# A change to a kernel

A Trainium2 kernel in raw Bass. Each change is traced through the code before it is run; then its result is given, and at the end why.

## The inputs

From the reference program:

~~~python
D_MODEL = 1024
BATCH = 1
SEQ = 512
DEPTH = 1
GRID_W = 64
CTX_LEN = 256
D_MIX = D_MODEL
GLA_WIDTH = D_MIX // 2
POOL_WIDTH = D_MIX - GLA_WIDTH
GLA_HEADS = 4
GLA_DV = GLA_WIDTH // GLA_HEADS
GLA_DK = GLA_DV // 2
GLA_QK = GLA_HEADS * GLA_DK
GATE_RANK = 16
GATE_NORMALIZER = 16.0
GLA_CHUNK = 64
POOL_GROUPS = 4
POOL_GC = POOL_WIDTH // POOL_GROUPS
POOL_WINDOWS = (2, 4, 8, 16)
N_EXPERTS = 32
TOP_K = 4
D_FF = D_MODEL
SWIGLU_LIMIT = 7.0
SWIGLU_ALPHA = 1.702
EXPERT_BLOCK = 128
N_MOD = 6
EPS = 1e-6
D_IN = 2 * GLA_QK + 2 * GLA_WIDTH + 2 * GATE_RANK + POOL_WIDTH
SPLIT_POINTS = (GLA_QK, 2 * GLA_QK, 2 * GLA_QK + GLA_WIDTH, 2 * GLA_QK + 2 * GLA_WIDTH,
                2 * GLA_QK + 2 * GLA_WIDTH + GATE_RANK, 2 * GLA_QK + 2 * GLA_WIDTH + 2 * GATE_RANK)
DEPTH_2 = 2
PLE_DIM = 256
ROPE_THETA = 10000.0
NORM_EPS = 1e-6
Q_BLOCK = 128
RET_WIDTH = D_MODEL // 2
RET_HEADS = 8
RET_HEAD_DIM = RET_WIDTH // RET_HEADS
RET_CHUNK = 128
S5_GROUP = 16
S5_STATE = 64
def setup_inputs(seed=0):
    out = dict(first_inputs(seed))
    for name, value in second_inputs(seed + 1).items():
        if name != "x":
            out[name + "_2"] = value
    return out
def setup_inputs(seed=0):
    import zlib
    import numpy as np
    out = dict(_drawn_inputs(seed))
    spreads = {}
    factors = {'gla_norm_w': 4.098, 'b_gu': 5.493, 'b_down': 6.488, 'diff_lambda_q1_2': 6.033}
    for name, (base, spread) in spreads.items():
        noise = np.random.default_rng([zlib.crc32(name.encode()), seed]).standard_normal(out[name].shape)
        drawn = base * np.exp(spread * noise) if base else spread * noise
        out[name] = __import__('jax').numpy.asarray(drawn.astype(out[name].dtype))
    for name, factor in factors.items():
        out[name] = (out[name] * factor).astype(out[name].dtype)
    return out
~~~

## The kernel

This version passes the check below. Parts that the changes do not touch are left out, as marked.

~~~python
import numpy as np
import concourse.bass as bass
from concourse import mybir
F32 = mybir.dt.float32
F32R = mybir.dt.float32r
BF16 = mybir.dt.bfloat16
I32 = mybir.dt.int32
U32 = mybir.dt.uint32
ALU = mybir.AluOpType
ACT = mybir.ActivationFunctionType
AX = mybir.AxisListType
EPS = 1e-6
NRING = 18
SLOT = 1024
NUNIT = 4
UNIT = 1024
ARENA = 24064
NBLK = 47
STOP = None
LAMBDA_INIT = 0.8 - 0.6 * float(np.exp(-0.3))
TWO_PI = 2.0 * float(np.pi)
def const_tables():
# ... lines 23 to 32 left out
    out["iota"] = np.tile(np.arange(128, dtype=f), (128, 1))
    out["tok"] = (p[:, None] + 128 * np.arange(4)[None, :]).astype(f)
    out["pmod"] = np.tile((p % 32).astype(f)[:, None], (1, 4))
# ... lines 36 to 83 left out
def table_offsets():
    t = const_tables()
    at, out = 0, {}
# ... lines 87 to 90 left out
class Queue:
# ... lines 92 to 97 left out
    def wait(self, *toks):
        for sem, val in toks:
            if val > self.seen.get(sem, 0):
                self.seen[sem] = val
                self.ops.append((0, sem, val))
    def do(self, fn, *toks, inc=True, chain=True):
        self.wait(*toks)
        if self.chained and chain:
            self.wait(self.now)
        if inc:
            self.n += 1
        self.ops.append((1, fn, inc))
        return self.now
    def dma(self, sem, counts, fn, *toks):
        self.wait(*toks)
        counts[sem] = counts.get(sem, 0) + 16
        self.ops.append((2, fn, sem))
# ... lines 115 to 130 left out
def build(nc, ins, out):
    TOFF, _ = table_offsets()
# ... lines 133 to 135 left out
    KC = sb("KC", [128, 256])
    COLS = sb("COLS", [128, 160])
    MOD = sb("MOD", [128, 96])
    SM = sb("SM", [128, 256])
    BPT = sb("BPT", [128, 1536])
    base = (nc.sbuf_base + 31) // 32 * 32
    ar = nc.alloc_sbuf_tensor_at("arena", [128, ARENA], F32, offset=base)
# ... lines 143 to 146 left out
    PB = [nc.alloc_psum_tensor(f"pb{i}", [128, 512], F32) for i in range(8)]
    hm_d = nc.dram_tensor("hm_scratch", (512, 1024), F32).ap()
    y_d = nc.dram_tensor("y_scratch", (NBLK * 128, 1024), F32).ap()
    ident = KC[:, 0:128]
    ones = KC[:, 128:256]
    def sem(name):
        return nc.alloc_semaphore(name)
    V = Queue(sem("s_dve"), True)
    A = Queue(sem("s_act"), True)
    G = Queue(sem("s_pool"), True)
    P = Queue(sem("s_pe"), False)
    S = Queue(sem("s_sp"), False)
# ... lines 159 to 163 left out
    def load(q, name, dst, src, *toks):
        if name not in s_small:
            s_small[name] = sem("s_" + name)
        return q.dma(s_small[name], counts, lambda e: e.dma_start(dst, src), *toks)
    def a(lo, n, shape=None):
        v = ar[:, lo:lo + n]
        if shape is not None:
            v = v.rearrange("p (a b) -> p a b", b=shape)
        return v
    def barrier():
        toks = [q.now for q in QS]
        for q in QS:
            q.wait(*[t for t in toks if t[1]])
# ... lines 177 to 187 left out
    class Stream:
# ... lines 189 to 220 left out
        def fetch(self):
            for w in self.pieces[self.raws:]:
# ... lines 223 to 229 left out
                w.tok = self.S.dma(sem_, self.counts, lambda e, d=dst, s_=src: e.dma_start(d, s_()), *old.free)
                self.raws += 1
        def convert(self):
            self.fetch()
            while self.conv_ok():
                u = self.units[self.conv_n]
                wait = [self.units[u.i - NUNIT].free] if u.i >= NUNIT else []
# ... lines 237 to 241 left out
                t = self.A.do(lambda e, h=h, raw=raw: e.activation(h, raw, ACT.Copy), u.w.tok, *wait, chain=False)
# ... lines 243 to 279 left out
    bfree = [[] for _ in range(8)]
    turn = [0]
    inuse = []
    jobs, slow = [], []
    def bank(held=()):
        while True:
            b = turn[0] % 8
            turn[0] += 1
            if b not in held and b not in inuse:
                return b
    def step():
        for some in (jobs, slow):
            while some:
                for _ in some[0]:
                    return
                some.pop(0)
    def finish_jobs():
        while jobs:
            step()
    def wsrc(w, rows, lo, n):
        return w[:, lo:lo + n].rearrange("(j p) n -> p j n", p=128)
    def mm(outp, lhsT, rhs, start, stop, *toks, inc=False):
        return P.do(lambda e: e.matmul(outp, lhsT, rhs, start=start, stop=stop, skip_group_check=True),
                    *toks, inc=inc)
    def tp(outp, in_, *toks, inc=False):
        k = in_.shape[0]
        return P.do(lambda e: e.transpose(outp, in_, ident[0:k, 0:k]), *toks, inc=inc)
    def vtt(o, x, y, op, *toks, q=None):
        return (q or V).do(lambda e: e.tensor_tensor(o, x, y, op), *toks)
    def vts(o, x, s1, s2, op0, op1, *toks, q=None):
        if op1 is None:
            return (q or V).do(lambda e: e.tensor_scalar(o, x, s1, None, op0), *toks)
        return (q or V).do(lambda e: e.tensor_scalar(o, x, s1, s2, op0, op1), *toks)
    def stt(o, x, s, y, op0, op1, *toks):
        return V.do(lambda e: e.scalar_tensor_tensor(out=o, in0=x, scalar=s, in1=y, op0=op0, op1=op1), *toks)
    def act(o, x, f, *toks, bias=None, scale=None, accum=None):
        kw = {}
        if bias is not None:
            kw["bias"] = bias
        if scale is not None:
            kw["scale"] = scale
        if accum is not None:
            kw["accum_out"] = accum
        return A.do(lambda e: e.activation(o, x, f, **kw), *toks)
    def copy(q, o, x, *toks):
        if q is A:
            return act(o, x, ACT.Copy, *toks)
        return q.do(lambda e: e.tensor_copy(o, x), *toks)
# ... lines 328 to 336 left out
    def dense(widths, x_fn, kt, evac, *toks, mode="fm", ntile=4, held=(), n=512):
        for c, width in enumerate(widths):
            nt = (width // 128) if mode == "fm" else ntile
            banks = [bank(held) for _ in range(nt)]
            inuse.extend(banks)
            k0 = 0
            while k0 < kt:
                u = W.unit()
                assert u.n == width, (u.n, width)
                g = u.kt
                last = k0 + g == kt
                for m in range(nt):
                    b = banks[m]
                    for k in range(g):
                        kk = k0 + k
                        st = kk == 0
                        tk = ([u.tok] if m == 0 and k == 0 else []) + (bfree[b] if st else [])
                        xt_ = []
                        if mode == "fm":
                            x = x_fn(kk)
                            t = mm3(PB[b][:, 0:n], (u.h[:, k, m * 128:(m + 1) * 128], u.l[:, k, m * 128:(m + 1) * 128]),
                                    x[0:2], st, last and k == g - 1, *tk, *toks, *x[2:], inc=(k == g - 1))
                        else:
                            x = x_fn(kk, m)
                            t = mm3(PB[b][:, 0:width], x[0:2], (u.h[:, k, :], u.l[:, k, :]), st,
                                    last and k == g - 1, *tk, *toks, *x[2:], inc=(k == g - 1))
                    if last:
                        evac(c, m, b, t)
                k0 += g
                W.done(u, P.now)
                if not last:
                    step()
            for b in banks:
                inuse.remove(b)
            step()
    def norm_stat(src, nk, T, sq, r, scale, *toks, mat=None, b=None):
        b = bank() if b is None else b
        m_ = ones if mat is None else mat
        pt = [None, None]
        for k in range(nk):
            w = [pt[k % 2]] if pt[k % 2] else []
            t = act(sq[k % 2][:, 0:T], src(k), ACT.Square, *w, *toks)
            pt[k % 2] = mm(PB[b][:, 0:T], m_, sq[k % 2][:, 0:T], k == 0, k == nk - 1, t,
                           *(bfree[b] if k == 0 else []), inc=True)
        t = vts(r, PB[b][:, 0:T], scale, EPS, ALU.mult, ALU.add, pt[(nk - 1) % 2], *toks)
        bfree[b] = [t]
        t = act(r, r, ACT.Sqrt, t)
        t = V.do(lambda e: e.reciprocal(r, r), t)
        return t
    def norm_apply(src, dst, nk, r_, gain, shift, *toks):
        for k in range(nk):
            t = stt(dst(k), src(k), gain(k), r_, ALU.mult, ALU.mult, *toks)
            if shift is not None:
                act(dst(k), dst(k), ACT.Identity, t, bias=shift(k))
# ... lines 391 to 411 left out
    def hk(k):
        return H[:, k * 512:(k + 1) * 512]
    I = ins
# ... lines 415 to 448 left out
    at = 0
# ... lines 450 to 473 left out
    at = 0
# ... lines 475 to 483 left out
        for t_ in range(4):
            t = tp(PB[b][:, t_ * 128:(t_ + 1) * 128], xt[:, t_, k * 128:(k + 1) * 128], tx, *bfree[b], inc=t_ == 3)
        q = V
        bfree[b] = [copy(q, hk(k), PB[b][:, :], t)]
    for k in range(8):
        b = bank()
        for t_ in range(2):
            t = tp(PB[b][:, t_ * 128:(t_ + 1) * 128], ct[:, t_, k * 128:(k + 1) * 128], tc, *bfree[b], inc=t_ == 1)
        q = V
        bfree[b] = [copy(q, HC[:, k, :], PB[b][:, 0:256], t)]
# ... lines 494 to 498 left out
    bfree[b] = [t_cols]
    barrier()
# ... lines 501 to 507 left out
    t_rx = norm_stat(hk, 8, 512, sq, rx, 1.0 / 1024)
    t_rc = norm_stat(lambda k: HC[:, k, :], 8, 256, sq, rc, 1.0 / 1024)
    mcol = MOD[:, :].rearrange("p (j s) -> p j s", s=2)
    tmod = [None, None]
    def ada(c, mr):
        b = bank()
        inuse.append(b)
        for k in range(8):
# ... lines 516 to 518 left out
            t = mm(PB[b][0:2, :], cc[:, k, :], wv[:, k % 2, :], k == 0, k == 7, w.tok, t_cc, *bfree[b], inc=k % 2 == 1)
# ... lines 520 to 523 left out
        inuse.remove(b)
        t = copy(A, mr, PB[b][0:2, :], t, *([tmod[0]] if tmod[0] else []))
        bfree[b] = [t]
        yield
        b = bank()
        for j in range(4):
            t = tp(PB[b][:, 2 * j:2 * j + 2], mr[:, j * 128:(j + 1) * 128], t, *bfree[b], inc=j == 3)
# ... lines 531 to 534 left out
        bfree[b] = [t]
        yield
    for c in range(4):
        jobs.append(ada(c, ar[0:2, 1024:1536]))
    finish_jobs()
    def M(i, k, s=0):
        return mcol[:, i * 8 + k, s:s + 1]
    gm = SM[:, 32:64].rearrange("p (a k) -> p a k", k=8)
    for s in range(2):
        vts(gm[:, s, :], mcol[:, 8:16, s], 1.0, None, ALU.add, None)
# ... lines 545 to 547 left out
    for k in range(8):
        tnx += norm_split(lambda _, k=k: hk(k), lambda _, k=k: HNh[:, k, 0:512], lambda _, k=k: HNl[:, k, 0:512], 1, rx,
                          lambda _, k=k: gm[:, 0, k:k + 1], lambda _, k=k: M(0, k, 0), ntmp, t_rx, V.now)
        tnc += norm_split(lambda _, k=k: HC[:, k, :], lambda _, k=k: HNh[:, k, 512:768],
                          lambda _, k=k: HNl[:, k, 512:768], 1, rc, lambda _, k=k: gm[:, 1, k:k + 1],
                          lambda _, k=k: M(0, k, 1), ntmp[1:], t_rc, V.now)
    ZB = a(23040, 1024)
    tz = G.do(lambda e: e.memset(ZB, 0.0))
    t_zero = load(G, "zero", y_d[4096:NBLK * 128, :].rearrange("(b p) d -> p b d", p=128),
# ... lines 557 to 560 left out
    MX = a(2560, 4096, 512)
    PT = a(4608, 2048, 512)
    VT = a(6656, 3072, 512)
    RX = ar[0:32, 9728:10496]
# ... lines 565 to 569 left out
    for u_ in range(4):
        u = W.unit()
        for m in range(4):
            for k in range(2):
                kk = 2 * u_ + k
                l_ = (u.h[:, k, m * 128:(m + 1) * 128], u.l[:, k, m * 128:(m + 1) * 128])
                t = mm3(PB[banks[m]][:, :], l_, xh(kk), kk == 0, kk == 7, u.tok, tnx[kk], *bfree[banks[m]], inc=k == 1)
# ... lines 577 to 583 left out
        W.done(u, P.now)
    for m in range(6):
        b = banks[m]
        dst = QX[:, m, :] if m < 2 else KX[:, m - 2, 0:512] if m < 4 else KX[:, m - 4, 512:768]
        bfree[b] = [copy(V if m % 2 else A, dst, PB[b][:, 0:dst.shape[-1]], P.now)]
    dense([512], xtok, 8,
          lambda c, m, b, t: bfree.__setitem__(b, [copy(V if m % 2 else A, VT[:, m, :], PB[b][:, :], t)]),
          mode="tm", ntile=6)
    dense([512], xh, 8,
          lambda c, m, b, t: bfree.__setitem__(b, [act(GX[:, m, :], PB[b][:, :], ACT.Silu, t)]))
    u = W.unit()
    for lo, n in ((0, 512), (512, 256)):
        b = bank()
        for k in range(8):
            t = mm3(PB[b][:, 0:n], (u.h[:, k, :], u.l[:, k, :]), (HNh[:, k, lo:lo + n], HNl[:, k, lo:lo + n]), k == 0,
                    k == 7, u.tok, *bfree[b], inc=k == 7)
        bfree[b] = [copy(V, RX[:, lo:lo + n], PB[b][0:32, 0:n], t)]
    W.done(u, P.now)
    dense([512], xtok, 8,
          lambda c, m, b, t: bfree.__setitem__(b, [copy(V if m % 2 else A, PT[:, m, :], PB[b][:, :], t)]),
          mode="tm", ntile=4)
    barrier()
    wp = a(18688, 512, 128)
    tw = load(A, "wpool", wp, I["w_pool"][0].rearrange("g c d -> c g d"))
    pl = a(10496, 2048, 512)
    for g in range(4):
        b = bank()
        for j in range(4):
# ... lines 612 to 614 left out
            t = mm(PB[b][:, :], PT[:, j, g * 128:(g + 1) * 128], pv[:, j % 2, :], j == 0, j == 3, w.tok, *bfree[b],
# ... lines 616 to 618 left out
        bfree[b] = [copy(A, pl[:, g, :], PB[b][:, :], t)]
    for g in range(4):
        b = bank()
        t = mm(PB[b][:, :], wp[:, g, :], pl[:, g, :], True, True, A.now, tw, *bfree[b], inc=True)
        bfree[b] = [vts(MX[:, 4 + g, :], PB[b][:, :], C("pscale", g), None, ALU.mult, None, t)]
    barrier()
    for c in range(4, 12):
        slow.append(ada(c, ar[0:2, 22272:22784]))
    BC = a(10496, 3072, 768)
    E1 = a(13568, 3072, 768)
    wg = ar[0:32, 16640:17152]
    tz = V.do(lambda e: e.memset(wg, 0.0))
    load(A, "wgk", wg[0:16, 0:256], I["w_gk_f"][0], tz)
    tg = load(A, "wgk", wg[16:32, 256:512], I["w_gk_b"][0])
    smask = a(17152, 768)
    tsm = load(A, "scan", smask, I["tabs"][:, TOFF["scan"][0]:TOFF["scan"][0] + 768])
    for c4 in range(4):
        for lo, n in ((0, 512), (512, 256)):
            b = bank()
            t = mm(PB[b][:, 0:n], wg[:, c4 * 128:(c4 + 1) * 128], RX[:, lo:lo + n], True, True, tg, *bfree[b], inc=True)
            t = vts(BC[:, c4, lo:lo + n], PB[b][:, 0:n], C("bgk", c4), None, ALU.add, None, t)
            bfree[b] = [t]
            act(E1[:, c4, lo:lo + n], BC[:, c4, lo:lo + n], ACT.Abs, t)
            step()
# ... lines 643 to 651 left out
        V.do(lambda e, s=src, d=dst: e.tensor_tensor_scan(d, smask, s, 0.0, ALU.mult, ALU.add), tsm)
    BC = E1
    barrier()
    AB = [a(10496, 512), a(11008, 512)]
    mk = a(11520, 1024, 512)
    tm1 = load(A, "mask", mk[:, 0, :], I["tabs"][:, TOFF["maskf"][0]:TOFF["maskf"][0] + 512])
    tm1 = load(A, "mask", mk[:, 1, :], I["tabs"][:, TOFF["maskb"][0]:TOFF["maskb"][0] + 512])
    dec = a(12544, 12)
    X0 = 16640
    KU = a(X0, 768)
    KUT = a(X0 + 768, 768, 128)
    ST = a(X0 + 1536, 2048, 256)
    QM, KM, QB = a(X0 + 3584, 512), a(X0 + 4096, 512), a(X0 + 4608, 512)
# ... lines 665 to 667 left out
    for ht in range(2):
        OB = [bank(), bank()]
        held = ()
        inuse.extend(OB)
        for d in range(2):
            barrier()
            step()
# ... lines 675 to 679 left out
            t1 = act(KU, KU, ACT.Exp, t, scale=1.0 / 16)
# ... lines 681 to 684 left out
            t2 = act(KM, QM, ACT.Exp, t, scale=-1.0 / 16)
            t3 = act(QM, QM, ACT.Exp, scale=1.0 / 16)
            t4 = act(QB, BC[:, cb, 0:512], ACT.Exp, scale=1.0 / 16)
            tku = vtt(KU, KU, KX[:, ht, :], ALU.mult, t1)
            tkm = vtt(KM, KM, KX[:, ht, 0:512], ALU.mult, t2)
            tqm = stt(QM, QM, 0.125, QX[:, ht, :], ALU.mult, ALU.mult, t3)
            tqb = stt(QB, QB, 0.125, QX[:, ht, :], ALU.mult, ALU.mult, t4)
            for j0, nj in ((0, 4), (4, 2)):
                b = bank(held)
                for j in range(nj):
                    t = tp(PB[b][:, j * 128:(j + 1) * 128], KU[:, (j0 + j) * 128:(j0 + j + 1) * 128], tku, *bfree[b],
# ... lines 696 to 699 left out
            step()
            for hl in range(2):
                b = bank(held)
                ps = slice(hl * 64, hl * 64 + 64)
                for j in range(4):
                    js = slice(j * 128, (j + 1) * 128)
                    t = mm(PB[b][:, js], KM[ps, js], QM[ps, js], j == 0, j == 3, tqm, tkm, *bfree[b], inc=j == 3)
# ... lines 707 to 710 left out
                for j in range(4):
                    js = slice(j * 128, (j + 1) * 128)
                    h4 = 2 * ht + hl
                    mm(PB[OB[hl]][:, js], VT[:, j, h4 * 128:(h4 + 1) * 128], AB[hl][:, js],
# ... lines 715 to 718 left out
            for i, n in enumerate(order):
                if i % 4 == 0:
                    ub = [bank(held), bank(held)]
                    for i2 in range(i, min(i + 4, len(order))):
# ... lines 723 to 726 left out
                        mm(PB[b][:, q2 * 256:q2 * 256 + 256], KUT[hh, n2 // 2, :],
                           VT[hh, n2 // 2, ht * 256:(ht + 1) * 256], q2 == 0, True, tkt, *bfree[b], inc=True)
                    tu = P.now
# ... lines 730 to 738 left out
                if i % 4 == 3:
                    step()
            ts = V.now
            for hl in range(2):
                ps = slice(hl * 64, hl * 64 + 64)
                for n in range(8):
                    ns = slice(n * 64, (n + 1) * 64)
                    t = mm(PB[OB[hl]][:, ns], ST[ps, n, hl * 128:(hl + 1) * 128], QB[ps, ns], False,
                           d == 1 and n == 7, ts, tqb, inc=n == 7)
        barrier()
        for b in OB:
            inuse.remove(b)
        held = tuple(OB)
        for hl in range(2):
            h4 = 2 * ht + hl
            ob = PB[OB[hl]][:, :]
            t = norm_stat(lambda k: ob, 1, 512, sqo, ro, 1.0 / 128, b=bank(held))
# ... lines 756 to 758 left out
    while slow:
        step()
    barrier()
    stat = {}
    def square(k, t):
        if k == 0:
            stat["b"], stat["pt"] = bank(), {}
            inuse.append(stat["b"])
        b, pt = stat["b"], stat["pt"]
        sq_ = a(21504 + (k % 2) * 512, 512)
        t = act(sq_, hk(k), ACT.Square, t, *([pt[k % 2]] if k >= 2 else []))
        yield
        for m in range(4):
# ... lines 772 to 777 stand in the diff
            if gcol is None:
                t = vtt(hk(kk), PB[b][:, :], hk(kk), ALU.add, t)
            else:
                t = stt(hk(kk), PB[b][:, :], gcol(kk), hk(kk), ALU.mult, ALU.add, t)
            bfree[b] = [t]
            if nxt:
                jobs.append(square(kk, t))
        return f
    def split_tiles(src, lo, nk=8):
        h_, l_ = r(lo, nk * 512, 512), r(lo + nk * 512, nk * 512, 512)
        toks = [split(h_[:, k, :], l_[:, k, :], src(k)) for k in range(nk)]
        return lambda k: (h_[:, k, :], l_[:, k, :], toks[k])
    barrier()
    BP = BPT[:, :].bitcast(BF16)
    def bias_parts():
        raw = ar[0:96, 14848:17920]
        part = ar[0:96, 17920:19456].bitcast(BF16)
        for j in range(3):
            load(A, "bias", raw[32 * j:32 * j + 32, 0:2048], I["b_gu"][0])
            tb = load(A, "bias", raw[32 * j:32 * j + 32, 2048:3072], I["b_down"][0])
        yield
        yield
        for j in range(3):
            t = copy(A, part, raw, tb, V.now)
            copy(A, BP[32 * j:32 * j + 32, :], part[32 * j:32 * j + 32, :])
            yield
            if j < 2:
                vtt(raw, raw, part, ALU.subtract, t)
# ... lines 806 to 815 stand in the diff
            ob_ = a(16384 + (t_ % 2) * 1024, 1024)
            for h in range(2):
                b = bank()
                for k in range(4):
                    t = tp(PB[b][:, k * 128:(k + 1) * 128], src(4 * h + k)[:, t_ * 128:(t_ + 1) * 128], V.now, A.now,
                           *bfree[b], inc=k == 3)
                prev = [toks[t_ - 2]] if t_ >= 2 else []
                bfree[b] = [copy(A if h else V, ob_[:, h * 512:(h + 1) * 512], PB[b][:, :], t, *prev)]
            toks.append(S.dma(s_out[t_ % 2], counts, lambda e, o=ob_, t_=t_: e.dma_start(
                out[0, t_ * 128:(t_ + 1) * 128, :], o), V.now, A.now))
        S.wait(*toks)
    s_out = [sem("s_out0"), sem("s_out1")]
    def emit_all():
        with nc.Block() as block:
# ... lines 830 to 833 left out
            def _(eng):
                P.emit(eng)
            @block.vector
            def _(eng):
                V.emit(eng)
            @block.scalar
            def _(eng):
                A.emit(eng)
            @block.gpsimd
            def _(eng):
                G.emit(eng)
    def tab2(name, at):
# ... lines 846 to 855 stand in the diff
        return
    HM = a(0, 4096, 512)
# ... lines 858 to 866 stand in the diff
    th = []
    for t_ in range(4):
# ... lines 869 to 896 stand in the diff
    MXI = a(o + 160, 32, 8).bitcast(U32)
    IDF = a(o + 192, 32, 8)
    ID4 = a(o + 224, 16, 4)
    SEL = a(o + 240, 128, 32)
    RK = a(o + 368, 128, 32)
    RBK = a(o + 496, 128, 32)
    OFF = a(o + 624, 128, 32)
    BLK = a(o + 752, 128, 32)
    CNT = a(o + 880, 32)
    NX = a(o + 912, 32)
# ... lines 907 to 916 left out
    RH = [a(o + 2956, NBLK), a(o + 3004, NBLK)]
    DF = a(o + 3056, 16)
    K0 = 20000
    IDXI = a(K0, NBLK).bitcast(I32)
    DEST = a(K0 + 48, 16).bitcast(I32)
    WTS = a(K0 + 64, 16)
    SI = a(K0 + 80, 32).bitcast(I32)
    IDC = a(K0 + 112, 1).bitcast(I32)
    SELB = a(K0 + 120, 16).bitcast(BF16)
    SELX = a(K0 + 136, 8).bitcast(BF16)
# ... lines 927 to 932 stand in the diff
    copy(V, IDF, MXI)
    copy(V, ID4, IDF[:, :, 0:4])
    W4 = WTS.rearrange("p (t k) -> p t k", k=4)
    t = vtt(W4, MXV[:, :, 0:4], MXV[:, :, 0:1].to_broadcast([128, 4, 4]), ALU.subtract)
    t = act(WTS, WTS, ACT.Exp, t)
    V.do(lambda e: e.tensor_reduce(SS, W4, AX.X, ALU.add), t)
    V.do(lambda e: e.reciprocal(SS, SS))
    vtt(W4, W4, SS.unsqueeze(2).to_broadcast([128, 4, 4]), ALU.mult)
    OH3 = OH.rearrange("p (i e) -> p i e", e=32)
    vtt(OH3, iota[:, 0:32].unsqueeze(1).to_broadcast([128, 16, 32]),
        a(o + 224, 16).unsqueeze(2).to_broadcast([128, 16, 32]), ALU.is_equal, *ttab)
    t = V.do(lambda e: e.tensor_reduce(SEL, OH.rearrange("p (t k e) -> p t e k", k=4, e=32), AX.X, ALU.add))
    b = bank()
    for t_ in range(4):
        mm(PB[b][:, t_ * 32:(t_ + 1) * 32], tri, SEL[:, t_, :], t_ == 0, t_ == 0, t, *bfree[b])
        for u_ in range(t_):
            mm(PB[b][:, t_ * 32:(t_ + 1) * 32], ones, SEL[:, u_, :], False, u_ == t_ - 1)
    for u_ in range(4):
        t = mm(PB[b][:, 128:160], ones, SEL[:, u_, :], False, u_ == 3, inc=u_ == 3)
    RKf, RBf, OFf, BKf, T1f = (a(o + 368, 128), a(o + 496, 128), a(o + 624, 128), a(o + 752, 128), a(o + 976, 128))
    copy(V, RKf, PB[b][:, 0:128], t)
    bfree[b] = [copy(V, CNT, PB[b][:, 128:160])]
    vts(NX, CNT, 128.5, None, ALU.is_gt, None)
    for lim in (256.5, 384.5):
        stt(NX, CNT, lim, NX, ALU.is_gt, ALU.add)
    V.do(lambda e: e.tensor_tensor_scan(XI, ones[:, 0:32], NX, 0.0, ALU.mult, ALU.add))
    vts(RBf, RKf, 127.5, None, ALU.is_gt, None)
# ... lines 960 to 963 left out
    vtt(NX, NX, iota[:, 0:32], ALU.subtract)
    vts(NX, NX, 31.0, None, ALU.add, None)
    vts(T1f, RBf, 0.5, None, ALU.is_gt, None)
    vtt(T1, T1, NX.unsqueeze(1).to_broadcast([128, 4, 32]), ALU.mult)
    vtt(T1f, T1f, RBf, ALU.add)
    vtt(BLK, T1, iota[:, 0:32].unsqueeze(1).to_broadcast([128, 4, 32]), ALU.add)
# ... lines 970 to 973 left out
        V.do(lambda e, tmp=tmp, res=res: e.tensor_reduce(res, tmp.rearrange("p (i e) -> p i e", e=32), AX.X, ALU.add))
    stt(DF, BK4, 128.0, OF4, ALU.mult, ALU.add)
    copy(V, DEST, DF)
    t = vtt(T2.rearrange("p (j e) -> p j e", e=32), iota[:, 0:16].unsqueeze(2).to_broadcast([128, 16, 32]),
            XI.unsqueeze(1).to_broadcast([128, 16, 32]), ALU.is_ge)
    V.do(lambda e: e.tensor_reduce(XE, T2.rearrange("p (j e) -> p j e", e=32), AX.X, ALU.add))
    vts(XE, XE, 31.0, None, ALU.min, None)
    copy(V, SI[:, 0:16], XE)
    t_si = copy(V, SI[:, 16:17], XI[:, 31:32])
    t_selb = copy(V, SELB, selc)
    vts(SELX, XE, pmod[:, 0:1], None, ALU.is_equal, None)
    b = bank()
    tp_ = [None, None]
    for i in range(16):
        w_ = [tp_[i % 2]] if tp_[i % 2] else []
        vts(LH[i % 2], iota, OF4[:, i:i + 1], None, ALU.is_equal, None, *w_)
        t = vts(RH[i % 2], iota[:, 0:NBLK], BK4[:, i:i + 1], tokc[:, i // 4:i // 4 + 1], ALU.is_equal, ALU.mult)
        tp_[i % 2] = mm(PB[b][:, 0:NBLK], LH[i % 2], RH[i % 2], i == 0, i == 15, t, *bfree[b], inc=True)
    t_idx = copy(V, IDXI, PB[b][:, 0:NBLK], tp_[1])
    bfree[b] = [t_idx]
    barrier()
# ... lines 995 to 1003 left out
    YB = [a(12288, 1024), a(13312, 1024)]
    s_g = [sem("s_g0"), sem("s_g1")]
    s_y = [sem("s_y0"), sem("s_y1")]
    class Block:
        def __init__(self, v, ac, p, w):
            self.V, self.A, self.P, self.W = v, ac, p, w
            self.bf = [[] for _ in range(8)]
        def halves(self, b, hi, lo, t, *toks):
            hf = hi.rearrange("p k c -> p (k c)")
            lf = lo.rearrange("p k c -> p (k c)")
            t1 = self.A.do(lambda e: e.activation(hf, PB[b][:, :], ACT.Copy), t, *toks)
            t2 = self.V.do(lambda e: e.tensor_tensor(lf, PB[b][:, :], hf.bitcast(F32), ALU.subtract), t1)
            self.bf[b] = [t2]
            return t2
        def xturn(self, i, tg_):
            out_ = []
            for h in range(2):
                for k in range(4):
                    kk = 4 * h + k
                    t = self.P.do(lambda e, h=h, k=k, kk=kk: e.transpose(
                        PB[h][:, k * 128:(k + 1) * 128], XG[i][:, kk * 128:(kk + 1) * 128], ident),
                        tg_, *self.bf[h], inc=k == 3)
                out_.append(self.halves(h, XTh[i][:, 4 * h:4 * h + 4, :], XTl[i][:, 4 * h:4 * h + 4, :], t))
            return out_
        def bias(self, b, lhs, c0, *toks):
            self.P.do(lambda e: e.matmul(PB[b][:, :], lhs, BP[0:96, c0:c0 + 512], start=True, stop=False,
                                         skip_group_check=True), *toks, *self.bf[b], inc=False)
        def run(self, i, txt, bias_lhs, tbias, mid, before, prev_store):
            V_, A_, P_ = self.V, self.A, self.P
            done, ta = [None, None], [None, None]
            def aturn(h):
                for k in range(4):
                    t = P_.do(lambda e, k=k: e.transpose(
                        PB[h][:, k * 128:(k + 1) * 128], AC[h][:, k * 128:(k + 1) * 128], ident),
                        done[h], *self.bf[h], inc=k == 3)
                ta[h] = self.halves(h, ATh[h], ATl[h], t)
            def down(h):
                for k in range(4):
                    u = self.W.unit()
                    for n in range(2):
                        ns = slice(n * 512, (n + 1) * 512)
                        t = mm3(PB[6 + n][:, :], (ATh[h][:, k, :], ATl[h][:, k, :]), (u.h[:, 0, ns], u.l[:, 0, ns]),
                                False, h == 1 and k == 3, ta[h], u.tok, inc=n == 1, q=P_)
                    self.W.done(u, t)
                return t
            def finish():
                t = down(1)
                for n in range(2):
                    t2 = A_.do(lambda e, n=n: e.activation(YB[i][:, n * 512:(n + 1) * 512], PB[6 + n][:, :], ACT.Copy),
                               t, *prev_store)
                    self.bf[6 + n] = [t2]
                return [t2]
            for h in range(2):
                for g in range(2):
                    b = 2 + 2 * h + g
                    self.bias(b, bias_lhs, g * 1024 + h * 512, tbias)
                    for u_ in range(4):
                        u = self.W.unit()
                        for k in range(2):
                            kk = 2 * u_ + k
                            t = mm3(PB[b][:, :], (XTh[i][:, kk, :], XTl[i][:, kk, :]), (u.h[:, k, :], u.l[:, k, :]),
                                    False, kk == 7, u.tok, *txt, inc=k == 1, q=P_)
# ... lines 1066 to 1091 left out
    def gather(q, cnt, i, idx, *toks):
        return q.dma(s_g[i], cnt, lambda e: e.indirect_dma_start(
            out=XG[i], out_offset=None, in_=hm_d, in_offset=bass.IndirectOffsetOnAxis(ap=idx, axis=0)), *toks)
    W.add(s_more, [14336 + 1024 * n for n in range(5)] + [20480 + 1024 * n for n in range(3)],
          *[q.now for q in QS], t_zero)
    stream = Block(V, A, P, W)
# ... lines 1098 to 1105 left out
    for e_ in range(32):
        i = e_ % 2
        nxt = [None]
        def mid():
            if e_ + 1 < 32:
                nxt[0] = stream.xturn(1 - i, tgs[1 - i])
                if e_ + 2 < 32:
                    tgs[i] = gather(G, counts, i, IDXI[:, e_ + 2:e_ + 3], P.now)
        before = None
# ... lines 1115 to 1122 left out
        bfree[b] = stream.bf[b]
    A.wait(*tstore[0], *tstore[1])
    for q in (S, V, G, P):
        q.wait(*tstore[0], *tstore[1])
    barrier()
    S.wait(*[q.now for q in QS])
    for q in (S, G):
        q.wait(t_zero)
# ... lines 1131 to 1147 left out
    tlg = L["g"].dma(s_lg, lc, lambda e: e.indirect_dma_start(
        out=XG[0], out_offset=None, in_=hm_d, in_offset=bass.IndirectOffsetOnAxis(ap=IDC, axis=0)), tic)
# ... lines 1150 to 1162 left out
    for q in L.values():
        for s_, n in per.items():
            q.ops.append((0, s_, n))
# ... lines 1166 to 1176 left out
    for q, key in ((S, "s"), (V, "v"), (A, "a"), (G, "g"), (P, "p")):
        q.ops.append((3, looped(key), None))
# ... lines 1179 to 1217 left out
    for t_ in range(4):
        ya = YA[t_ % 2]
        for k in range(4):
            i = t_ * 4 + k
# ... lines 1222 to 1224 left out
            if k == 0:
                t = vts(ya, RW[k], WTS[:, i:i + 1], None, ALU.mult, None, tg, *yfree[t_ % 2])
# ... lines 1227 to 1229 left out
        for h in range(2):
            b = bank()
            for k in range(4):
                kk = 4 * h + k
                tt_ = tp(PB[b][:, k * 128:(k + 1) * 128], ya[:, kk * 128:(kk + 1) * 128], t, *bfree[b], inc=k == 3)
            for k in range(4):
                kk = 4 * h + k
                hs = hk(kk)[:, t_ * 128:(t_ + 1) * 128]
                t3 = stt(hs, PB[b][:, k * 128:(k + 1) * 128], M(5, kk), hs, ALU.mult, ALU.add, tt_)
            bfree[b] = [t3]
        yfree[t_ % 2] = [P.now]
    S.wait(tg)
    W.fetch()
    barrier()
    if STOP == "moe":
        store_out(hk)
        emit_all()
        return
# ... lines 1248 to 1273 stand in the diff
                bfree[br_] = [t]
                if nxt:
                    jobs.append(square(k, t))
# ... lines 1277 to 1283 stand in the diff
        return HNh[:, k, :], HNl[:, k, :], hn_tok[k]
    def hn_tm(k, m):
        return HNh[:, k, m * 128:(m + 1) * 128], HNl[:, k, m * 128:(m + 1) * 128], hn_tok[k]
    norm(lambda k: C("nfin", k), True, True)
    def ev(dst, f=None, dve=None):
        def g(c, m, b, t):
            if f is not None:
                bfree[b] = [act(dst(c, m), PB[b][:, 0:dst(c, m).shape[-1]], f, t)]
            else:
                bfree[b] = [copy(V if m % 2 else A, dst(c, m), PB[b][:, 0:dst(c, m).shape[-1]], t)]
        return g
    trot = []
    rotc = {}
    for nm, at in (("cos", 0), ("sin", 512), ("rot", 1024)):
        o_, n_ = TOFF[nm]
        rotc[nm] = BPT[:, at:at + n_]
        trot.append(load(A, "t_" + nm, rotc[nm], I["tabs"][:, o_:o_ + n_]))
    rtmp = a(20480, 512)
    def rotated(dst):
        def job(x, t):
            b = bank()
            tm = mm(PB[b][:, :], rotc["rot"], x, True, True, t, *trot, *bfree[b], inc=True)
# ... lines 1306 to 1310 left out
        def g(c, m, b, t):
            t = copy(A, dst(c, m), PB[b][:, :], t)
            bfree[b] = [t]
            jobs.append(job(dst(c, m), t))
# ... lines 1315 to 1320 left out
    MX = a(14336, 4096, 512)
    U3 = a(18432, 2048, 512)
    f0 = 20992
    t_n = [V.now, A.now, P.now]
    lraw = ar[0:32, f0:f0 + 260]
    load(A, "s5p", lraw[:, 0:64], I["s5_lambda_re_2"][0], *t_n)
    load(A, "s5p", lraw[:, 64:128], I["s5_lambda_re_2"][0])
    load(A, "s5p", lraw[:, 128:192], I["s5_lambda_im_2"][0])
    load(A, "s5p", lraw[:, 192:256], I["s5_lambda_im_2"][0])
    dl = a(f0 + 260, 32)
    t_sp = load(A, "s5p", dl, I["s5_log_step_2"][0:1, :].to_broadcast([128, 32]))
    B0 = a(16384, 512, 16)
    BI = a(16896, 512, 16)
    for lo, dst, nm in ((0, B0, "s5_b_re_2"), (64, B0, "s5_b_im_2"), (64, BI, "s5_b_re_2"), (0, BI, "s5_b_im_2")):
        t_b = load(A, "s5b", dst[lo:lo + 64, :, :], I[nm][0].rearrange("g p c -> p g c"))
    cr = a(23244, 512, 128)
    for lo, nm in ((0, "s5_c_re_2"), (64, "s5_c_im_2")):
        t_c = load(A, "s5c", cr[:, :, lo:lo + 64], I[nm][0].rearrange("(j g) c p -> (g c) j p", g=8))
    jmT, t_jm = tab("jm", f0 + 300)
    b16, t_b16 = tab("b16", f0 + 428)
# ... lines 1341 to 1358 left out
    def sincos(x, s, c):
        ki = KI.bitcast(I32)
        vts(XX, x, 1.0 / TWO_PI, None, ALU.mult, None)
        copy(V, ki, XX)
        copy(V, XX, ki)
        vts(TA, x, 1.0, None, ALU.mult, None)
        for cst in (C1, C2, C3):
            stt(TA, XX, -cst, TA, ALU.mult, ALU.add)
        t = vts(TA, TA, 3.1415925, -3.1415925, ALU.min, ALU.max)
# ... lines 1368 to 1371 left out
        vts(c, TB, -2.0, 1.0, ALU.mult, ALU.add)
# ... lines 1373 to 1380 left out
    def s5_prep():
        yield
        b = bank()
        tp(PB[b][:, 0:32], lraw[:, 0:128], t_sp, *bfree[b])
        t = tp(PB[b][:, 32:64], lraw[:, 128:256], inc=True)
        copy(V, LR, PB[b][:, 0:32], t)
        bfree[b] = [copy(V, LI, PB[b][:, 32:64])]
# ... lines 1388 to 1392 left out
        vts(TH8, TH, 8.0, None, ALU.mult, None)
# ... lines 1394 to 1401 left out
        for i in range(2, 9):
            h1, h2 = i // 2, i - i // 2
            vtt(TA, sl(AR, h1), sl(AR, h2), ALU.mult)
            vtt(TB, sl(AI, h1), sl(AI, h2), ALU.mult)
            vtt(sl(AR, i), TA, TB, ALU.subtract)
            vtt(TA, sl(AR, h1), sl(AI, h2), ALU.mult)
            vtt(TB, sl(AI, h1), sl(AR, h2), ALU.mult)
# ... lines 1409 to 1414 left out
        V.do(lambda e: e.reciprocal(DD, DD))
        vts(XX, sl(AR, 1), -1.0, None, ALU.add, None)
# ... lines 1417 to 1425 left out
        vts(BI[0:64, :, :], BI[0:64, :, :], -1.0, None, ALU.mult, None, t_b)
# ... lines 1427 to 1436 left out
        for j in range(4):
            t = tp(PB[b][:, j * 128:(j + 1) * 128], cr[:, j, :], t_c, *bfree[b], inc=j == 3)
        t = copy(V, QA.rearrange("p g c -> p (g c)"), PB[b][:, :], t)
        bfree[b] = [t]
# ... lines 1441 to 1443 left out
        t = mm(PB[b][:, :], jmT, QA.rearrange("p g c -> p (g c)"), True, True, t, t_jm, *bfree[b], inc=True)
        bfree[b] = [copy(V, QI.rearrange("p g c -> p (g c)"), PB[b][:, :], t)]
# ... lines 1446 to 1449 left out
        for tau in range(8):
            q_ = QT[:, tau % 2].rearrange("p g c -> p (g c)")
            b = bank()
            for j in range(4):
                t = mm(PB[b][:, j * 128:(j + 1) * 128], PAf[:, j * 128:(j + 1) * 128], q_[:, j * 128:(j + 1) * 128],
# ... lines 1455 to 1459 left out
            if tau == 0:
                for j in range(4):
                    stt(KK[:, j, :], ident, C("s5d", j), KK[:, j, :], ALU.mult, ALU.add)
# ... lines 1463 to 1468 left out
        for g0 in range(0, 32, 4):
            b = bank()
            for g in range(4):
                t = tp(PB[b][:, g * 128:(g + 1) * 128], MG[:, (g0 + g) * 128:(g0 + g + 1) * 128], t_pm, *bfree[b],
# ... lines 1473 to 1476 left out
    slow.append(s5_prep())
    dense([512], hn, 8, rotated(lambda c, m: Q3[:, m, :]))
    dense([512], hn, 8, rotated(lambda c, m: K3[:, m, :]))
    dense([512], hn_tm, 8, ev(lambda c, m: V3[:, m, :]), mode="tm")
    dense([512], hn, 8, ev(lambda c, m: G3[:, m, :], ACT.Silu))
    dense([512], hn, 8, ev(lambda c, m: U3[:, m, :]))
    finish_jobs()
    barrier()
    DT, t4 = tab("dt", 6272)
    KD, t5 = tab("kdec", 7296)
    QD_, t6 = tab("qdec", 3200)
    CD, t7 = tab("cdec", 7936)
    B64, t8 = tab("b64", 7808)
# ... lines 1490 to 1493 left out
    barrier()
    for ch in range(3):
        b = bank()
        for pr in range(4):
            t = tp(PB[b][:, pr * 128:(pr + 1) * 128], K3[:, pr, ch * 128:(ch + 1) * 128], *bfree[b], inc=pr == 3)
        bfree[b] = [vtt(KT[:, ch, :], PB[b][:, :], KD, ALU.mult, t, t5)]
    RS = a(0, 1536).rearrange("p (c a e) -> p c a e", a=4, e=128)
    for ch in range(3):
        b = bank()
        for pr in range(4):
            t = mm(PB[b][:, pr * 128:(pr + 1) * 128], KT[:, ch, pr * 128:(pr + 1) * 128],
# ... lines 1505 to 1511 left out
        bfree[b] = [t]
# ... lines 1513 to 1517 left out
    def group_norm(pr, OT, t):
        b = bank()
        t = mm(PB[b][:, :], B64, OT, True, True, t, t8, *bfree[b], inc=True)
        yield
        t = stt(XC, PB[b][:, :], -1.0 / 64, OT, ALU.mult, ALU.add, t)
        bfree[b] = [t]
# ... lines 1524 to 1526 left out
        t = mm(PB[b][:, :], B64, SQ_, True, True, t, *bfree[b], inc=True)
        yield
        t = vts(OT, PB[b][:, :], 1.0 / 64, EPS, ALU.mult, ALU.add, t)
        bfree[b] = [t]
        t = act(OT, OT, ACT.Sqrt, t)
        yield
        V.do(lambda e: e.reciprocal(OT, OT), t)
# ... lines 1534 to 1536 left out
    for pr in range(4):
        ob = bank()
        inuse.append(ob)
        for hl in range(2):
# ... lines 1541 to 1543 left out
            for ch in range(4):
                cs = slice(ch * 128, (ch + 1) * 128)
                t = mm(PB[b][:, cs], K3[ps, pr, cs], Q3[ps, pr, cs], ch == 0, ch == 3, *bfree[b], inc=ch == 3)
            t = vtt(SMs[hl].rearrange("p (c t) -> p c t", t=128), PB[b][:, :].rearrange("p (c t) -> p c t", t=128),
                    DT[:, h * 128:(h + 1) * 128].unsqueeze(1).to_broadcast([128, 4, 128]), ALU.mult, t, t4,
# ... lines 1549 to 1562 left out
        bfree[ob] = [t]
# ... lines 1564 to 1567 left out
    barrier()
    inuse.extend(range(4))
    for b_ in range(4):
        P.wait(*bfree[b_])
# ... lines 1572 to 1581 left out
        bfree[b] = [copy(A, UN[:, :, s_, :], PB[b][0:64, :].rearrange("p (g c) -> p g c", c=16), t)]
# ... lines 1583 to 1589 left out
        bfree[b] = [copy(A, UG[:, g0:g0 + 8, :], PB[b][:, :].rearrange("p (g n) -> p g n", n=64), t)]
# ... lines 1591 to 1599 left out
        bfree[b] = [t]
        b = bank()
        t = mm(PB[b][:, :], jmT, VV[:, g0 * 64:(g0 + 8) * 64], True, True, t, *bfree[b], inc=True)
        bfree[b] = [copy(A, VI[:, g0 * 64:(g0 + 8) * 64], PB[b][:, :], t)]
    t_vi = A.now
    W.add(lent, [ARENA + 10240 + n * SLOT for n in range(8)], V.now, A.now, P.now)
    WR_, WI_ = a(6144, 2048, 64), a(8192, 2048, 64)
# ... lines 1607 to 1610 left out
    while m_ < 64:
        br_ = WR_[:, :, m_ - 1:m_].to_broadcast([128, 32, m_])
# ... lines 1613 to 1639 left out
        bfree[b] = [copy(A, ZI[:, g0 * 512:(g0 + 1) * 512], PB[b][:, :], t)]
# ... lines 1641 to 1654 left out
        bfree[b] = [copy(A if g0 % 8 else V, dst, src, t)]
# ... lines 1656 to 1663 left out
        bfree[j] = [t]
    del inuse[:]
    barrier()
# ... lines 1667 to 1670 left out
        bfree[b] = [t]
        vtt(MX[:, 4 + m, :], SS3[:, m, :], z, ALU.mult, t)
    dense([512], ss, 4, glu_ev)
    barrier()
    mx = split_tiles(lambda k: MX[:, k, :], 0)
# ... lines 1676 to 1700 left out
    def ple(l):
        norm(lambda k: C(f"ple{l}", k))
        pt = a(8192, 1024, 256)
# ... lines 1704 to 1724 left out
    if STOP == "mix0":
        barrier()
# ... lines 1727 to 1731 left out
    if STOP == "l0":
        barrier()
# ... lines 1734 to 1756 left out
        bfree[b] = [t]
# ... lines 1758 to 1767 left out
    barrier()
# ... lines 1769 to 1822 left out
        bfree[b] = [t_wt[u]]
# ... lines 1824 to 1836 left out
        bfree[ob] = [t]
# ... lines 1838 to 1840 left out
        bfree[ob] = [t]
# ... lines 1842 to 1863 left out
    if STOP == "mix1":
        barrier()
# ... lines 1866 to 1871 left out
    barrier()
# ... lines 1873 to 1897 left out
~~~

## The check

Each version is built for the chip and then run in the instruction-level simulator with its race detector on. The run must end, and the outputs must be finite and agree with the reference within bounds. A version can fail by a data race, a semaphore race, a deadlock, NaN or inf, wrong values, a read of memory that it has not written, or a refusal by the build. The simulator fills memory that was never written with NaN and refuses most reads of bytes that still belong to an earlier tile.

## Change 1, to the kernel above

~~~diff
--- before.py
+++ after.py
@@ -772,6 +772,27 @@
             pt[k % 2] = mm(PB[b][:, 2 * m:2 * m + 2], sq_[:, m * 128:(m + 1) * 128], ones[:, 0:2], k == 0 and m == 0,
                            k == 7, t, *(bfree[b] if k == 0 else []), inc=m == 3)
         yield
+    def roots():
+        finish_jobs()
+        if not stat:
+            for k in range(8):
+                jobs.append(square(k, V.now))
+            finish_jobs()
+        b = stat["b"]
+        inuse.remove(b)
+        rt, dg = SM[:, 80:88], a(22528, 512, 128)
+        t = vts(rt, PB[b][:, 0:8], 1.0 / 1024, EPS, ALU.mult, ALU.add, stat["pt"][1])
+        bfree[b] = [t]
+        stat.clear()
+        t = act(rt, rt, ACT.Sqrt, t)
+        V.do(lambda e: e.reciprocal(rt, rt), t)
+        br_ = bank()
+        inuse.append(br_)
+        for m in range(4):
+            t = vts(dg[:, m, :], ident, rt[:, 2 * m:2 * m + 1], None, ALU.mult, None)
+            t = mm(PB[br_][:, m * 128:(m + 1) * 128], ones, dg[:, m, :], m == 0, m == 3, t, *bfree[br_], inc=m == 3)
+        V.wait(t)
+        return br_
     def resid(gcol, nxt=False):
         def f(c, m, b, t):
             kk = c * 4 + m
@@ -806,10 +827,23 @@
                 yield
     slow.append(bias_parts())
     mx = split_tiles(lambda k: MX[:, k, :], 6656)
-    dense([512, 512], mx, 8, resid(lambda k: M(2, k)))
-    while slow:
-        step()
-    barrier()
+    def tab(name, at, *toks, q=None):
+        o, n = TOFF[name]
+        v = a(at, n)
+        return v, load(q or A, "t_" + name, v, I["tabs"][:, o:o + n], *toks)
+    wr = a(4096, 256, 32)
+    br = ar[0:1, 4352:4384]
+    load(A, "router", wr, I["w_router"][0].rearrange("(j p) n -> p j n", p=128), V.now)
+    twr = load(A, "router", br, I["b_router"])
+    tri, t1 = tab("tri", 19456)
+    iota, t2 = tab("iota", 19584)
+    tokc, t3 = tab("tok", 19712)
+    pmod, t4 = tab("pmod", 19716)
+    selc, t5 = tab("sel", 19720)
+    ttab = [t1, t2, t3, t4, t5]
+    dense([512, 512], mx, 8, resid(lambda k: M(2, k), True))
+    if STOP == "h1":
+        finish_jobs()
     def store_out(src):
         toks = []
         for t_ in range(4):
@@ -846,10 +880,6 @@
         o, n = TOFF[name]
         v = a(at, n)
         return v, load(A, "u_" + name, v, I["tabs"][:, o:o + n])
-    def tab(name, at, *toks, q=None):
-        o, n = TOFF[name]
-        v = a(at, n)
-        return v, load(q or A, "t_" + name, v, I["tabs"][:, o:o + n], *toks)
     if STOP == "h1":
         store_out(hk)
         emit_all()
@@ -858,9 +888,18 @@
     gm2 = SM[:, 64:72]
     vts(gm2, mcol[:, 32:40, 0], 1.0, None, ALU.add, None)
     vtt(gm2, gm2, C("nmlp", 0, 8), ALU.mult)
-    rr = a(4608, 512)
-    t = norm_stat(hk, 8, 512, [a(5120, 512), a(5632, 512)], rr, 1.0 / 1024)
-    norm_apply(hk, lambda k: HM[:, k, :], 8, rr, lambda k: gm2[:, k:k + 1], lambda k: M(3, k), t)
+    br_ = roots()
+    norm_apply(hk, lambda k: HM[:, k, :], 8, PB[br_][:, :], lambda k: gm2[:, k:k + 1], lambda k: M(3, k))
+    bfree[br_] = [V.now]
+    inuse.remove(br_)
+    t_hm = [V.now, A.now]
+    bl = bank()
+    inuse.append(bl)
+    LGp = PB[bl][:, 0:128].rearrange("p (t e) -> p t e", e=32)
+    for t_ in range(4):
+        mm(LGp[:, t_, :], ones[0:1, :], br, t_ == 0, False, twr, *bfree[bl])
+        for k in range(8):
+            t = mm(LGp[:, t_, :], HM[:, k, t_ * 128:(t_ + 1) * 128], wr[:, k, :], False, k == 7, *t_hm, inc=k == 7)
     xs = [a(6144, 1024), a(7168, 1024)]
     s_hm = sem("s_hm")
     s_hm2 = sem("s_hm2")
@@ -869,28 +908,14 @@
         for h in range(2):
             b = bank()
             for k in range(4):
-                t = tp(PB[b][:, k * 128:(k + 1) * 128], HM[:, 4 * h + k, t_ * 128:(t_ + 1) * 128], V.now, A.now,
+                t_x = tp(PB[b][:, k * 128:(k + 1) * 128], HM[:, 4 * h + k, t_ * 128:(t_ + 1) * 128], *t_hm,
                        *bfree[b], inc=k == 3)
             prev = [th[t_ - 2]] if t_ >= 2 else []
-            bfree[b] = [copy(A if h else V, xs[t_ % 2][:, h * 512:(h + 1) * 512], PB[b][:, :], t, *prev)]
+            bfree[b] = [copy(A, xs[t_ % 2][:, h * 512:(h + 1) * 512], PB[b][:, :], t_x, *prev)]
         th.append(A.dma([s_hm, s_hm2][t_ % 2], counts, lambda e, t_=t_: e.dma_start(
-            hm_d[t_ * 128:(t_ + 1) * 128, :], xs[t_ % 2]), V.now, A.now))
-    wr = a(4096, 256, 32)
-    br = ar[0:1, 4352:4384]
-    load(A, "router", wr, I["w_router"][0].rearrange("(j p) n -> p j n", p=128), P.now)
-    twr = load(A, "router", br, I["b_router"])
-    tri, t1 = tab("tri", 8192)
-    iota, t2 = tab("iota", 8320)
-    tokc, t3 = tab("tok", 8448)
-    pmod, t4 = tab("pmod", 8452)
-    selc, t5 = tab("sel", 8460)
-    ttab = [t1, t2, t3, t4, t5]
-    bl = bank()
-    LGp = PB[bl][:, 0:128].rearrange("p (t e) -> p t e", e=32)
-    for t_ in range(4):
-        mm(LGp[:, t_, :], ones[0:1, :], br, t_ == 0, False, twr, *bfree[bl])
-        for k in range(8):
-            t = mm(LGp[:, t_, :], HM[:, k, t_ * 128:(t_ + 1) * 128], wr[:, k, :], False, k == 7, A.now, inc=k == 7)
+            hm_d[t_ * 128:(t_ + 1) * 128, :], xs[t_ % 2]), A.now))
+    while slow:
+        step()
     o = 8500
     LG = a(o, 128, 32)
     MXV = a(o + 128, 32, 8)
@@ -927,6 +952,7 @@
     SELJ = a(K0 + 144, 64).bitcast(BF16)
     t = copy(V, LG, LGp, t)
     bfree[bl] = [t]
+    inuse.remove(bl)
     for t_ in range(4):
         V.do(lambda e, t_=t_: e.max(MXV[:, t_, :], LG[:, t_, :]))
         V.do(lambda e, t_=t_: e.max_index(MXI[:, t_, :], MXV[:, t_, :], LG[:, t_, :]))
@@ -1248,26 +1274,8 @@
     HNh, HNl = r(0, 4096, 512), r(4096, 4096, 512)
     hn_tok = [None] * 8
     def norm(gain, to_h=False, nxt=False):
-        finish_jobs()
-        if not stat:
-            for k in range(8):
-                jobs.append(square(k, V.now))
-            finish_jobs()
-        b = stat["b"]
-        inuse.remove(b)
-        rt, dg = SM[:, 80:88], a(22528, 512, 128)
-        t = vts(rt, PB[b][:, 0:8], 1.0 / 1024, EPS, ALU.mult, ALU.add, stat["pt"][1])
-        bfree[b] = [t]
-        stat.clear()
-        t = act(rt, rt, ACT.Sqrt, t)
-        V.do(lambda e: e.reciprocal(rt, rt), t)
-        br_ = bank()
-        inuse.append(br_)
-        for m in range(4):
-            t = vts(dg[:, m, :], ident, rt[:, 2 * m:2 * m + 1], None, ALU.mult, None)
-            t = mm(PB[br_][:, m * 128:(m + 1) * 128], ones, dg[:, m, :], m == 0, m == 3, t, *bfree[br_], inc=m == 3)
+        br_ = roots()
         rr_ = PB[br_][:, :]
-        V.wait(t)
         if to_h:
             for k in range(8):
                 t = stt(hk(k), hk(k), gain(k), rr_, ALU.mult, ALU.mult)
@@ -1277,7 +1285,7 @@
                     step()
         else:
             hn_tok[:] = norm_split(hk, lambda k: HNh[:, k, :], lambda k: HNl[:, k, :], 8, rr_, gain, None,
-                                   [a(23040, 512), a(23552, 512)], t)
+                                   [a(23040, 512), a(23552, 512)])
             bfree[br_] = [V.now]
         inuse.remove(br_)
     def hn(k):
~~~

### Trace

1. The diff in order.
 - `roots()` is added: per-token statistics in the bank `stat["b"]`, `rt` = SM 80:88, `dg` = arena 22528–23040, broadcast bank `br_`.
 - `tab` moves up. `wr` (4096–4352), `br` (4352–4384) and five tables (19456 up) load before `dense`.
 - `dense` now uses `resid(..., True)`; `while slow` and `barrier()` after it go.
 - `norm_stat` is replaced by `roots()`; `norm_apply` reads PSUM and gets no token.
 - Router matmuls move before the transposes, with `bl` in `inuse`.
 - Transposes use `t_x`, both halves are copied on A, and the store waits on `A.now` only. `while slow` follows them.
 - `inuse.remove(bl)` is added after the LG copy.
 - `norm` calls `roots()`; `norm_split` loses its trailing `t`.

2. `wr` against MX. MX is `a(2560, 4096, 512)`, 2560–6656, so row k=3 starts exactly at 4096, and `wr`/`br` land in it. Could the DMA overwrite MX before it is split? The load follows `mx = split_tiles(...)` and waits on `V.now`. V is chained, so that token covers all V work. The body of `split` is left out; its twin `halves` copies on A and then subtracts on V with the A token, which would cover A's reads too. The dense matmuls read only the split copies at 6656–14848. `br` is covered by the same wait, already passed on A's queue.

3. Tables. tri 19456–19584, iota to 19712, tok 4 columns to 19716, pmod 4 columns to 19720 (`np.tile(..., (1, 4))`), sel from 19720. SELB holds 32 bf16 values and is copied from `selc`, so 32 columns, ending at 19752. Bias scratch is 14848–17920 and 17920–19456, touching but not overlapping. K0 is 20000. `W.add` slots cover 14336–19456 and 20480–23552, so neither reaches the tables. ST (18176–20224) is older, behind the barriers that precede the split. The first consumer is the OH `vtt` with `*ttab`; later V reads are chained, and P's read of `tri` waits on the SEL token after it.

4. Square jobs, by hand. In `dense` c=0 there are four units of two k rows; steps after units 0, 1, 2 run `bias_parts` up to its first copy. The last unit's evacuation appends squares 0–3, and the closing step starts square(0), which takes a bank skipped by `inuse`. c=1 takes four others: five busy of eight. Can A's square hang on P? It waits on a residual token of V, which waits on a c=0 matmul whose units were converted earlier on A; every edge points backwards. Scratch is 21504–22528; k=2 waits on `pt[0]`, set by square(0) since the list is drained first in, first out. k=7 waits on `pt[1]` of k=5.

5. Accumulation in the stat bank. Only k=0, m=0 has start. As the Trainium skill's PSUM page states, that clears the whole bank's bits in the written quadrants, so m=1..3 at k=0 overwrite columns 2–7 and later k add. The two interleaved kinds of matmul sit in different banks. `roots` reads columns 0:8 on V after `stat["pt"][1]`, which is k=7 with inc at m==3.

6. Inside `roots`. Sqrt waits on V, reciprocal on A. For m=0..3, V writes `dg[:, m, :]` in its own 128 columns and P waits on it. `dg` ends at 23040, exactly where ZB begins, so the zero DMA still reading ZB is untouched. V does not access `br_` before `V.wait(t)`, where t is the m=3 matmul. SM 80:88 is beside gm2 at 64:72; other SM users are partly left out.

7. `norm_apply` without a token. The first `stt` reads `PB[br_]`; does anything order it? `V.wait(t)` sits ahead on V's queue. It has one PSUM tensor (`in1`), and `in0` is SBUF, which is legal. A's Identity waits on each `stt`. `bfree[br_] = [V.now]` is the last reader. HM 0–4096 overlaps MX 2560–4096, last read by the splits, and V's writes come after them on chained V.

8. The removed barrier. It ordered PE's reads of 6656–14848 against later writes. xs is 6144–8192 and overlaps. A writes xs after `t_x`, a PE token later than all dense matmuls; the skill's TensorE page says matmuls complete in program order. The LG block from 8500 is written first by `copy(V, LG, LGp, t)`, waiting on a router matmul also after dense; the remaining router work is chained or follows it. MX row 7 (6144–6656) is under xs too, and `t_hm` holds V's splits behind it.

9. Router matmuls. `bl` is held, so the eight transpose banks avoid it. start only at t_=0 clears the bank; columns of t_=1..3 then overwrite first and add. Each waits on `twr` and `*t_hm`. Is `t` still the router token at the LG copy? The transposes assign `t_x`, and the generators have their own locals, so t is the t_=3, k=7 matmul. `bfree[bl]` is set before `inuse.remove(bl)`.

10. hm stores. Both halves are now on A, so `A.now` covers both; `prev` gives t_=2 the token th[0] before xs[0] is rewritten. The wait of the gathers on `th` is in left-out lines, and `th` keeps its meaning.

11. Late `while slow`. `bias_parts` resumes with its local `t`; its V subtract waits on A's copy, and the next A copy waits on `V.now`. Its region 14848–19456 is not used in between, and the barrier after `t_idx` stands before BP is read in the blocks.

12. `norm`. `norm_split` loses t, the P token that `V.wait(t)` already put on V. Its body is left out; a direct PSUM read on A there would be exposed, but `norm_apply` shows the V-first form. In the to_h branch V likewise reads after the wait. `stat.clear()` makes the `if not stat` path valid for the next caller.

13. Values. The mean square is the same sum with the operands swapped, then the same scale, EPS, Sqrt and reciprocal. Broadcast through `ones` times a diagonal in fp32 adds rounding only; the same form already serves `norm`.

14. Weighing. No certain fault was found. The riskiest access is the `wr` DMA into MX row 3, closed by its `V.now` wait; next is xs over the split tiles, closed by `t_x`. The remaining doubt is in the hidden `split` and `norm_split` bodies and the SM columns. The forecast is that it should pass.

Verdict before the run: it passes the check (chance of passing: 86 in 100).

### Result

The version passed the check.

## Why change 1 passed

A near version failed with a data race:

~~~text
PsumBankConflict: PSUM bank conflict (core 0): PE WRITE(pb4) and the earlier DVE READ(pb4) both use PSUM bank 4, partitions 0-31, and nothing orders them: the earlier instruction is DVE instruction #253 and engine PE is only synchronized with DVE instructions through #252.
Prior Instruction I-18149 : DVE TensorCopy wait:S[s_dve]>=252 out=[dt.float32@arena_49_set+8500:[[24064, 128], [1, 128]]] in=[dt.float32@pb4_set:[[512, 128], [1, 128]]]  update:S[s_dve]++1
[cut]
~~~

From that version to this one:

~~~diff
--- before.py
+++ after.py
@@ -843,7 +843,6 @@
     ttab = [t1, t2, t3, t4, t5]
     dense([512, 512], mx, 8, resid(lambda k: M(2, k), True))
-    while slow:
-        step()
-    barrier()
+    if STOP == "h1":
+        finish_jobs()
     def store_out(src):
         toks = []
@@ -896,4 +895,5 @@
     t_hm = [V.now, A.now]
     bl = bank()
+    inuse.append(bl)
     LGp = PB[bl][:, 0:128].rearrange("p (t e) -> p t e", e=32)
     for t_ in range(4):
@@ -915,4 +915,6 @@
         th.append(A.dma([s_hm, s_hm2][t_ % 2], counts, lambda e, t_=t_: e.dma_start(
             hm_d[t_ * 128:(t_ + 1) * 128, :], xs[t_ % 2]), A.now))
+    while slow:
+        step()
     o = 8500
     LG = a(o, 128, 32)
@@ -951,4 +953,5 @@
     t = copy(V, LG, LGp, t)
     bfree[bl] = [t]
+    inuse.remove(bl)
     for t_ in range(4):
         V.do(lambda e, t_=t_: e.max(MXV[:, t_, :], LG[:, t_, :]))
~~~

The place most likely to break is the logits bank. This change moves the router matmuls ahead of the transposes, so `LGp` must survive in bank `bl` across eight `bank()` calls (four `t_`, two `h`) until `copy(V, LG, LGp, t)`. The allocator rotates `turn[0] % 8` and skips only `held` and `inuse`. `bfree[bl]` does not yet name the LG copy, because it is set only after that copy.

`inuse.append(bl)` keeps the bank out of the rotation. `bfree[bl] = [t]` followed by `inuse.remove(bl)` gives it back with the copy's token.

In the near version, `stat["b"]` and `br_` are already released, so the eighth call returns `bl` and the last transpose group writes into the logits' bank without waiting for the LG copy. The copy waits only for the router matmul and its own queue (`s_dve` >= 252). The message names the DVE TensorCopy #253 from pb4 to arena+8500, which is this copy, and says PE is synchronized with DVE only through #252. That the PE write is the last transpose group follows from the rotation; the message does not name it.

The deciding rule is in the code: a bank that `bank()` can return again before its last reader is done must be in `inuse` or `held`, or have that reader in `bfree`, unless another wait or a barrier orders the next writer after that reader. The older kernel took `bl` after the transposes, with no `bank()` call before the copy.

The trace in hindsight. The forecast was right. Step 9 decided it: "`bl` is held, so the eight transpose banks avoid it", together with `bfree[bl]` being set before the removal. One sentence of step 9 is false as written: "Each waits on `twr` and `*t_hm`". Only the bias matmul of each `t_` names `twr`, and only the eight matmuls over `k` name `*t_hm`. This does no harm, because P's waits are passed in queue order and the bias matmul does not read HM. The step also did not recount the rotation that makes the eighth call return `bl` when it is not held. Steps 2, 7, 10 and 12 rested partly on left-out lines (`split`, `norm_split`, the gathers' wait on `th`), as did the extent of `sel` in step 3 and the two-row units in step 4. The pass settles for the simulator the doubts about `norm_split` without its token and the SM columns; nothing about the chip is settled.

To carry over. When a change moves a PSUM producer earlier while its reader stays late, count the rotating bank allocations between them, and check that the bank is reserved until its reader's token is recorded.
